# A change to a kernel

A Trainium2 kernel in Tile. Each change is traced through the code before it is run; then its result is given, and at the end why.

## The inputs

From the reference program:

~~~python
D_MODEL = 2048
BATCH = 1
SEQ = 256
DEPTH = 2
N_MEM = 256
GRID_W = 64
HEAD_DIM = 128
MIX_WIDTH = D_MODEL
MEM_HEADS = 4
MEM_WIDTH = MEM_HEADS * HEAD_DIM
TOK_WIDTH = MIX_WIDTH - MEM_WIDTH
CHUNK = 128
A_GROUPS = TOK_WIDTH // HEAD_DIM
A_GROUP_DIM = HEAD_DIM
Q_HEADS = TOK_WIDTH // HEAD_DIM
KV_HEADS = 4
Q_PER_KV = Q_HEADS // KV_HEADS
KV_WIDTH = KV_HEADS * HEAD_DIM
Q_BLOCK = 128
ROPE_THETA = 10000.0
ROPE_PAIRS = HEAD_DIM // 4
D_FF = ((8 * D_MODEL // 3 + 255) // 256) * 256
N_MIXERS = 2
N_A = (DEPTH + 1) // 2
N_B = DEPTH // 2
EPS = 1e-6
kernel_name = "hybrid_gmlp_axial_gqa_memory_encoder"
_drawn_inputs = setup_inputs
def setup_inputs(seed: int = 0) -> dict:
    key = jax.random.key(seed)
    ks = jax.random.split(key, 20)
    f32 = jnp.float32
    def nrm(k, shape, fan_in):
        return jax.random.normal(k, shape, f32) * (fan_in ** -0.5)
    def gain(k, shape):
        return 1.0 + 0.02 * jax.random.normal(k, shape, f32)
    return {
        "x": jax.random.normal(ks[0], (BATCH, SEQ, D_MODEL), f32),
        "mem": jax.random.normal(ks[1], (BATCH, N_MEM, D_MODEL), f32),
        "g_mix": gain(ks[2], (DEPTH, D_MODEL)),
        "g_ffn": gain(ks[3], (DEPTH, D_MODEL)),
        "w_in_a": nrm(ks[4], (N_A, D_MODEL, 2 * TOK_WIDTH + MEM_WIDTH), D_MODEL),
        "g_v_a": gain(ks[5], (N_A, TOK_WIDTH)),
        "w_spatial": nrm(ks[6], (N_A, A_GROUPS, CHUNK, CHUNK), CHUNK),
        "b_spatial": 0.02 * jax.random.normal(ks[7], (N_A, A_GROUPS, CHUNK), f32),
        "w_in_b": nrm(ks[8], (N_B, D_MODEL, TOK_WIDTH + 2 * KV_WIDTH + MEM_WIDTH), D_MODEL),
        "g_q_b": gain(ks[9], (N_B, HEAD_DIM)),
        "g_k_b": gain(ks[10], (N_B, HEAD_DIM)),
        "g_mem": gain(ks[11], (DEPTH, D_MODEL)),
        "w_mem_kv": nrm(ks[12], (DEPTH, D_MODEL, 2 * MEM_WIDTH), D_MODEL),
        "g_mq": gain(ks[13], (DEPTH, HEAD_DIM)),
        "g_mk": gain(ks[14], (DEPTH, HEAD_DIM)),
        "w_out": nrm(ks[15], (DEPTH, MIX_WIDTH, D_MODEL), MIX_WIDTH),
        "w_gate_up": nrm(ks[16], (DEPTH, D_MODEL, 2 * D_FF), D_MODEL),
        "w_down": nrm(ks[17], (DEPTH, D_FF, D_MODEL), D_FF),
    }
def setup_inputs(seed=0):
    import zlib
    import numpy as np
    out = dict(_drawn_inputs(seed))
    spreads = {}
    factors = {'g_mix': 3.162,
     'g_ffn': 3.025,
     'g_v_a': 4.681,
     'b_spatial': 4.845,
     'g_q_b': 8.0,
     'g_k_b': 8.0,
     'g_mem': 8.0,
     'g_mq': 8.0,
     'g_mk': 8.0}
    for name, (base, spread) in spreads.items():
        noise = np.random.default_rng([zlib.crc32(name.encode()), seed]).standard_normal(out[name].shape)
        drawn = base * np.exp(spread * noise) if base else spread * noise
        out[name] = __import__('jax').numpy.asarray(drawn.astype(out[name].dtype))
    for name, factor in factors.items():
        out[name] = (out[name] * factor).astype(out[name].dtype)
    return out
~~~

## The kernel

This version passes the check below.

~~~python
from contextlib import ExitStack
import numpy as np
import concourse.bass as bass
import concourse.tile as tile
from concourse import mybir
from concourse.masks import make_identity
from concourse._compat import with_exitstack
F32 = mybir.dt.float32
F32R = mybir.dt.float32r
U16 = mybir.dt.uint16
AF = mybir.ActivationFunctionType
ALU = mybir.AluOpType
AX = mybir.AxisListType
P = 128
D = 2048
S = 256
DEPTH = 2
HD = 128
TOK = 1536
MEMW = 512
DFF = 5632
GRID_W = 64
ROPE_THETA = 10000.0
EPS = 1e-6
NB = 512
NT = S // P
KD = D // P
KC2 = 2
KC4 = 4
MIX_TILES = 36
FFN_TILES = 26
W_TILES = 3
RAW_TILES = 4
KC3 = 3
class Parts:
    def __init__(self):
        self.ap, self.whole = {}, {}
    def put(self, kc, t, hi, lo):
        self.ap[kc, t] = (hi, lo)
    def get(self, kc, t):
        return self.ap[kc, t]
@with_exitstack
def encoder(ctx: ExitStack, tc: tile.TileContext, x, mem, g_mix, g_ffn, w_in_a, g_v_a, w_spatial, b_spatial,
            w_in_b, g_q_b, g_k_b, g_mem, w_mem_kv, g_mq, g_mk, w_out, w_gate_up, w_down, rope_c, rope_s, out):
    nc = tc.nc
    PS = bass.MemoryType.PSUM
    const = ctx.enter_context(tc.tile_pool(name="const", bufs=1))
    xp = ctx.enter_context(tc.tile_pool(name="xp", bufs=1))
    hp = ctx.enter_context(tc.tile_pool(name="hp", bufs=16))
    wp = ctx.enter_context(tc.tile_pool(name="wp", bufs=W_TILES))
    kp = ctx.enter_context(tc.tile_pool(name="kp", bufs=2))
    sp = ctx.enter_context(tc.tile_pool(name="sp", bufs=4))
    dram = ctx.enter_context(tc.tile_pool(name="dram", bufs=1, space=bass.MemoryType.DRAM))
    psa = ctx.enter_context(tc.tile_pool(name="psa", bufs=4, space=PS))
    psm = ctx.enter_context(tc.tile_pool(name="psm", bufs=4, space=PS))
    room = {}
    uid = [0]
    def nm(s):
        uid[0] += 1
        return f"{s}_{uid[0]}"
    def big(dt=F32, shape=None):
        return room["p"].tile(shape or [P, NB], dt, tag="a", name=nm("a"))
    def small(n, long=False):
        return sp.tile([P, n], F32, tag=f"{'r' if long else 's'}{n}", name=nm(f"s{n}"), bufs=8 if long else 6)
    def misc():
        return psm.tile([P, NB], F32, tag="m", name=nm("m"))
    def v4(a):
        return a.rearrange("p (c n) -> p c n", n=P)
    def bcast4(col):
        return col.unsqueeze(2).to_broadcast([P, 4, P])
    junk = kp.tile([P, 2 * P], F32, name="junk", bufs=1)
    clock = [0]
    queue = []
    def later(delay, fn):
        queue.append((clock[0] + delay, len(queue), fn))
    def tick():
        clock[0] += 1
        run_due(clock[0])
    def run_due(until):
        while True:
            due = sorted(q for q in queue if q is not None and q[0] <= until)
            if not due:
                return
            queue[due[0][1]] = None
            due[0][2]()
    def flush():
        run_due(1 << 30)
    ident = const.tile([P, P], F32, name="ident")
    make_identity(nc, ident)
    mhalf = const.tile([P, 8], F32, name="mhalf")
    nc.gpsimd.memset(mhalf, -0.5)
    X = [[xp.tile([P, NB], F32, name=f"x_{t}_{j}") for j in range(4)] for t in range(NT)]
    def load_x(t, j):
        nc.sync.dma_start(X[t][j], x[0, t * P:(t + 1) * P, j * NB:(j + 1) * NB])
    gst, gcol = {}, {}
    def load_gain(kind, g, tile):
        gst[kind] = tile
        nc.scalar.dma_start(gst[kind], g.rearrange("l (c p) -> (l c) p", p=P))
    def gain_columns(kind):
        gcol[kind] = const.tile([P, 32], F32, name=f"gcol_{kind}")
        gps = misc()
        nc.tensor.transpose(gps[:, :32], gst[kind], ident[:32, :32])
        nc.vector.tensor_copy(gcol[kind], gps[:, :32])
    def gslice(kind, l):
        return gcol[kind][:, 16 * l:16 * l + 16]
    load_gain("mix", g_mix, kp.tile([32, P], F32, tag="sg", name="gst_mix", bufs=2))
    nc.scalar.activation(junk[:, :8], mhalf, AF.Square)
    load_x(0, 0)
    gain_columns("mix")
    bcol = const.tile([P, 12], F32, name="bcol")
    ghead, rope_t = {}, {}
    def load_tables(l):
        names = [(f"mq{l}", g_mq[l], True), (f"mk{l}", g_mk[l], False)]
        if l:
            names += [("q", g_q_b[0], True), ("k", g_k_b[0], False)]
            r = big()
            for i, (key, src) in enumerate((("c", rope_c), ("s", rope_s))):
                rope_t[key] = v4(r)[:, NT * i:NT * i + NT]
                nc.gpsimd.dma_start(rope_t[key], src.rearrange("(t p) d -> p t d", p=P))
        t = big()
        for i, (key, src, query) in enumerate(names):
            ghead[key] = t[:, i * P:(i + 1) * P]
            nc.gpsimd.dma_start(ghead[key], src.partition_broadcast(P))
            if query:
                nc.gpsimd.tensor_scalar(ghead[key], ghead[key], HD ** -0.5, 0.0, ALU.mult, ALU.add)
    def load_rest_of_constants():
        t = big()
        load_gain("mem", g_mem, t[:32, :P])
        load_gain("ffn", g_ffn, t[:32, P:2 * P])
        gst["bias"] = t[:12, 2 * P:3 * P]
        nc.scalar.dma_start(gst["bias"], b_spatial[0])
    def columns():
        gain_columns("mem")
        gain_columns("ffn")
        bps = misc()
        nc.tensor.transpose(bps[:, :12], gst["bias"], ident[:12, :12])
        nc.vector.tensor_copy(bcol, bps[:, :12])
    def rsqrt_mean(ss, n, width, r=None):
        m = small(n)
        nc.gpsimd.tensor_scalar(m, ss, 1.0 / width, EPS, ALU.mult, ALU.add)
        if r is None:
            r = small(n, long=True)
        nc.gpsimd.tensor_tensor(r, m, mhalf[:, :n], ALU.pow)
        return r
    def split(src, shape):
        hi = big(F32R, shape)
        lo = big(F32R, shape)
        nc.scalar.copy(hi, src)
        nc.vector.tensor_tensor(lo, src, hi.bitcast(F32), ALU.subtract)
        return hi, lo
    def matmul3(out, a, b, start, stop):
        nc.tensor.matmul(out, lhsT=a[0], rhs=b[0], start=start, stop=False)
        nc.tensor.matmul(out, lhsT=a[1], rhs=b[0], start=False, stop=False)
        nc.tensor.matmul(out, lhsT=a[0], rhs=b[1], start=False, stop=stop)
    def transpose4(src, dst):
        for c in range(4):
            nc.tensor.transpose(dst[:, c * P:(c + 1) * P], src[:, c * P:(c + 1) * P], ident)
    def turned(src, ticks, then):
        a, b = big(F32, [P, 4, P]), big(F32, [P, 4, P])
        planes, back = [i.bitcast(U16).rearrange("p c n -> p (c n)") for i in (a, b)]
        nc.scalar.copy(planes.rearrange("p (h n) -> p h n", h=2), src.bitcast(U16).rearrange("p (n h) -> p h n", h=2))
        nc.scalar.dma_start_transpose(back.rearrange("p (c n) -> p c n", n=P), planes)
        def finish():
            nc.scalar.copy(planes.rearrange("p (n h) -> p n h", h=2), back.rearrange("p (h n) -> p n h", h=2))
            then(a)
        later(ticks, finish)
    def square_sum(src, out):
        for i in range(2):
            nc.scalar.activation(junk, src[:, 2 * P * i:2 * P * (i + 1)], AF.Square, accum_out=out[:, i:i + 1])
    def norm_piece(src, t, j, g, parts, keep):
        tp = misc()
        transpose4(src, tp)
        gained(tp, t, j, g, parts, keep)
        return tp
    def kept(dt, shape):
        return hp.tile(shape, dt, tag="h", name=nm("h"))
    def gained(tp, t, j, g, parts, keep):
        hi = keep(F32R, [P, 4, P])
        lo = keep(F32R, [P, 4, P])
        for c in range(4):
            gc = g[:, 4 * j + c:4 * j + c + 1]
            nc.scalar.activation(hi[:, c, :], v4(tp)[:, c, :], AF.Copy, scale=gc)
            nc.vector.scalar_tensor_tensor(lo[:, c, :], v4(tp)[:, c, :], gc, hi[:, c, :].bitcast(F32), ALU.mult,
                                           ALU.subtract)
            parts.put(4 * j + c, t, hi[:, c, :], lo[:, c, :])
        parts.whole[j, t] = hi, lo
    class Norm:
        def __init__(self):
            self.ss = [small(8, long=True) for _ in range(NT)]
        def add(self, src, t, j):
            square_sum(src, self.ss[t][:, 2 * j:2 * j + 2])
        def finish(self, out=(None, None)):
            self.r = []
            for t in range(NT):
                tot = small(1)
                nc.vector.tensor_reduce(tot, self.ss[t], AX.X, ALU.add)
                self.r.append(rsqrt_mean(tot, 1, D, out[t]))
    def halves(raw, n, step=KC4):
        hi = wp.tile([P, KC4, NB], F32R, tag="whi", name=nm("whi"))[:, :n]
        lo = wp.tile([P, KC4, NB], F32R, tag="wlo", name=nm("wlo"))[:, :n]
        for c in range(0, n, step):
            cut = slice(c, min(c + step, n))
            nc.scalar.copy(hi[:, cut], raw[:, cut])
            nc.vector.tensor_tensor(lo[:, cut], raw[:, cut], hi[:, cut].bitcast(F32), ALU.subtract)
        return [(hi[:, c, :], lo[:, c, :]) for c in range(n)]
    class Linear:
        def __init__(self, parts, w, n0, nk=KD):
            self.parts, self.w, self.n0, self.left, self.first, self.raw = parts, w, n0, nk, True, {}
            self.acc = [psa.tile([P, NB], F32, tag="acc", name=nm("acc")) for _ in range(NT)]
        def fetch(self, k0, n):
            raw = wp.tile([P, KC4, NB], F32, tag="raw", name=nm("raw"), bufs=RAW_TILES)
            src = self.w[k0 * P:(k0 + n) * P, self.n0:self.n0 + NB]
            nc.sync.dma_start(raw[:, :n], src.rearrange("(c p) n -> p c n", p=P))
            self.raw[k0] = raw
        def run(self, units):
            for k0, n in units:
                if k0 not in self.raw:
                    self.fetch(k0, n)
                raw = self.raw.pop(k0)
                parts = halves(raw[:, :n], n, KC2)
                for s in range(0, n, KC2):
                    m = min(KC2, n - s)
                    self.left -= m
                    for t in range(NT):
                        for c in range(m):
                            matmul3(self.acc[t], self.parts.get(k0 + s + c, t), parts[s + c],
                                    self.first and c == 0, self.left == 0 and c == m - 1)
                    self.first = False
                    tick()
            return self.acc
    kd = [(k, KC4) for k in range(0, KD, KC4)]
    def linear(parts, w, n0, units=kd, nk=KD):
        return Linear(parts, w, n0, nk).run(units)
    def activation_sums(a0, a1):
        q = big(F32, [P, 4, P])
        nc.vector.tensor_tensor(q[:, 0], a1[:, 0], a1[:, 1], ALU.subtract)
        nc.vector.tensor_tensor(q[:, 2], a1[:, 0], a0[:, 0], ALU.subtract)
        nc.vector.tensor_tensor(q[:, 1], a0[:, 0], q[:, 0], ALU.subtract)
        nc.vector.tensor_tensor(q[:, 3], a0[:, 1], q[:, 1], ALU.subtract)
        hi, lo = split(q, [P, 4, P])
        return [(hi[:, i, :], lo[:, i, :]) for i in range(4)]
    class Pair:
        def __init__(self, parts, sums, w, na, nb, order, fast, into=None):
            self.parts, self.sums, self.w, self.na, self.nb, self.into = parts, sums, w, na, nb, into
            self.bank, self.part, self.ready = {}, {}, {}
            self.order, self.fast = order, fast
            some = [i for i in order if i in fast]
            many = len(order) - len(some)
            self.of = {1: len(some), 5: len(some), 6: len(some), 7: len(some), 8: 2 * many}
            self.most = len(some) + 2 * many
            self.inmost = some[-1] if some else None
            self.out = into
        def run(self, follow=None):
            for n, i in enumerate(self.order):
                self.prepare(i)
                if n + 1 < len(self.order):
                    self.prepare(self.order[n + 1])
                elif follow:
                    follow.prepare(follow.order[0])
                (self.seven if i in self.fast else self.eight)(i, *self.ready.pop(i))
                if i == self.inmost:
                    self.inner()
        def prepare(self, i):
            if i in self.ready:
                return
            raw = self.fetch(i)
            self.ready[i] = (raw,)
            if i in self.fast:
                T = room["p"].tile([P, KC3, NB], F32, tag="T", name=nm("T"), bufs=2)
                nc.vector.tensor_tensor(raw[:, 0], raw[:, 0], raw[:, 1], ALU.add)
                nc.vector.tensor_tensor(T[:, 0], raw[:, 0], raw[:, 3], ALU.add)
                nc.vector.tensor_tensor(T[:, 1], T[:, 0], raw[:, 1], ALU.subtract)
                nc.vector.tensor_tensor(T[:, 2], T[:, 0], raw[:, 2], ALU.add)
                self.ready[i] = raw, T
        def fetch(self, i):
            raw = wp.tile([P, KC4, NB], F32, tag="raw", name=nm("raw"), bufs=RAW_TILES)
            rows = slice(2 * i * P, (2 * i + 2) * P)
            for cut, n0 in ((slice(1, 3), self.na), (slice(0, 4, 3), self.nb)):
                nc.sync.dma_start(raw[:, cut], self.w[rows, n0:n0 + NB].rearrange("(c p) n -> p c n", p=P))
            return raw
        def add(self, name, a, b):
            if name not in self.bank:
                self.bank[name] = misc() if name in (1, 5, 6, 7) else psa.tile([P, NB], F32, tag="acc", name=nm("acc"))
                self.part[name] = 0
            self.part[name] += 1
            matmul3(self.bank[name], a, b, self.part[name] == 1, self.part[name] == self.of.get(name, self.most))
        def seven(self, i, raw, T):
            t1, w00, w10, w11 = halves(raw, KC4)
            t2, t3, t4 = halves(T, KC3)
            get, (q5, s2, q7, q3) = self.parts.get, self.sums[i]
            k0, k1 = 2 * i, 2 * i + 1
            inner = [(1, get(k0, 0), w00), (5, q5, t1), (6, s2, t2), (7, q7, t3)]
            outer = [(2, get(k1, 0), w10), (3, q3, w11), (4, get(k1, 1), t4)]
            if self.bank:
                inner, outer = inner[:1] + outer[:2], inner[1:] + outer[2:]
            for some in (inner, outer):
                for name, a, b in some:
                    self.add(name, a, b)
                tick()
        def eight(self, i, raw):
            done = i == self.order[-1]
            w01, w00, w10, w11 = halves(raw, 4)
            get, k0, k1 = self.parts.get, 2 * i, 2 * i + 1
            for t, names in ((0, (2, 3)), (1, (4, 8))):
                for name, pair in zip(names, ((w00, w10), (w01, w11))):
                    self.add(name, get(k0, t), pair[0])
                    self.add(name, get(k1, t), pair[1])
                if done:
                    self.outer(t)
                tick()
        def inner(self):
            b, o = self.bank, self.into
            e, v, f, y = [room["p"].tile([P, NB], F32, tag=f"e{i}", name=nm("e"), bufs=1) for i in range(4)]
            nc.scalar.copy(e, b[1])
            nc.vector.tensor_tensor(v, b[6], e, ALU.subtract)
            nc.vector.tensor_tensor(f, b[5], v, ALU.add)
            nc.vector.tensor_tensor(v, b[7], v, ALU.add)
            nc.vector.tensor_tensor(y, b[7], f, ALU.add)
            if o:
                for (t, n), x, op in (((0, 0), e, ALU.add), ((0, 1), f, ALU.add), ((1, 0), v, ALU.subtract),
                                      ((1, 1), y, ALU.add)):
                    later(1 + 2 * t + n, lambda o=o[t][n], x=x, op=op: nc.vector.tensor_tensor(o, o, x, op))
            self.out = o or [[e, f], [v, y]]
        def outer(self, t):
            o = self.out
            for n, name in enumerate(((2, 3), (4, 8))[t]):
                op = ALU.subtract if name == 4 and not self.into else ALU.add
                nc.vector.tensor_tensor(o[t][n], self.bank[name], o[t][n], op)
    def head_norm(acc, r, gain, rope=False):
        ss = small(8)
        for t in range(NT):
            for h in range(4):
                hs = slice(h * P, (h + 1) * P)
                nc.scalar.activation(junk[:, :P], acc[t][:, hs], AF.Square, scale=r[t],
                                     accum_out=ss[:, 4 * t + h:4 * t + h + 1])
        rh = rsqrt_mean(ss, 8, HD)
        res = []
        for t in range(NT):
            rr = small(4)
            nc.vector.tensor_scalar(rr, rh[:, 4 * t:4 * t + 4], r[t], None, ALU.mult)
            qn = big()
            for h in range(4):
                hs = slice(h * P, (h + 1) * P)
                nc.vector.scalar_tensor_tensor(qn[:, hs], acc[t][:, hs], rr[:, h:h + 1], gain, ALU.mult, ALU.mult)
            if rope:
                q5 = qn.rearrange("p (n a h e) -> p n a h e", a=2, h=2, e=32)
                t1 = big()
                nc.vector.tensor_tensor(v4(t1), v4(qn), rope_t["c"][:, t, :].unsqueeze(1).to_broadcast([P, 4, P]), ALU.mult)
                t2 = big()
                t25 = t2.rearrange("p (n a h e) -> p n a h e", a=2, h=2, e=32)
                rs4 = rope_t["s"][:, t, :].rearrange("p (a h e) -> p a h e", h=2, e=32)
                for h in range(2):
                    nc.vector.tensor_tensor(t25[:, :, :, h, :], q5[:, :, :, 1 - h, :],
                                            rs4[:, :, h, :].unsqueeze(1).to_broadcast([P, 4, 2, 32]), ALU.mult)
                nc.vector.tensor_tensor(t1, t1, t2, ALU.add)
                qn = t1
            res.append(qn)
        return res
    def heads_T(qn):
        hi = [big(F32R, [P, 2, S]) for _ in range(2)]
        lo = [big(F32R, [P, 2, S]) for _ in range(2)]
        for t in range(NT):
            ts = slice(t * P, (t + 1) * P)
            tp = misc()
            transpose4(qn[t], tp)
            for pr in range(2):
                src = v4(tp)[:, 2 * pr:2 * pr + 2, :]
                nc.scalar.copy(hi[pr][:, :, ts], src)
                nc.vector.tensor_tensor(lo[pr][:, :, ts], src, hi[pr][:, :, ts].bitcast(F32), ALU.subtract)
        return hi, lo
    def attend(qn, waits, keys, values, kv_of, kc0, parts):
        st = {}
        def head(p, h):
            return p[0][h // 2][:, h % 2, :], p[1][h // 2][:, h % 2, :]
        def queries():
            st["qT"] = heads_T(qn)
        def scores(pr):
            for h in (2 * pr, 2 * pr + 1):
                kp_ = head(keys(), kv_of(h))
                qp_ = head(st["qT"], h)
                sc = misc()
                for t in range(NT):
                    ts = slice(t * P, (t + 1) * P)
                    matmul3(sc[:, t * S:(t + 1) * S], (qp_[0][:, ts], qp_[1][:, ts]), kp_, True, True)
                nmx = small(2)
                nc.vector.tensor_reduce(nmx, sc.rearrange("p (t k) -> p t k", t=NT), AX.X, ALU.max, negate=True)
                pe = big()
                sm = small(2)
                for t in range(NT):
                    nc.scalar.activation(pe[:, t * S:(t + 1) * S], sc[:, t * S:(t + 1) * S], AF.Exp,
                                         bias=nmx[:, t:t + 1], accum_out=sm[:, t:t + 1])
                rcp = small(2)
                nc.vector.reciprocal(rcp, sm)
                for t in range(NT):
                    nc.vector.tensor_scalar(pe[:, t * S:(t + 1) * S], pe[:, t * S:(t + 1) * S], rcp[:, t:t + 1], None,
                                            ALU.mult)
                st["p", h] = pe
        def turn(pr):
            for h in (2 * pr, 2 * pr + 1):
                pn = st["p", h]
                pt = misc()
                for t in range(NT):
                    for kc in range(2):
                        nc.tensor.transpose(pt[:, kc * S + t * P:kc * S + (t + 1) * P],
                                            pn[:, t * S + kc * P:t * S + (kc + 1) * P], ident)
                st["t", h] = split(pt, [P, NB])
        def weigh(pr):
            V = values()
            po = misc()
            for hh in range(2):
                h = 2 * pr + hh
                kv = kv_of(h)
                phi, plo = st["t", h]
                for kc in range(2):
                    vhi, vlo = V[kc]
                    vs, ks = slice(kv * P, (kv + 1) * P), slice(kc * S, (kc + 1) * S)
                    matmul3(po[:, hh * S:(hh + 1) * S], (vhi[:, vs], vlo[:, vs]), (phi[:, ks], plo[:, ks]),
                            kc == 0, kc == 1)
            hi, lo = split(po.rearrange("p (h s) -> p h s", h=2), [P, 2, S])
            for hh in range(2):
                for t in range(NT):
                    ts = slice(t * P, (t + 1) * P)
                    parts.put(kc0 + 2 * pr + hh, t, hi[:, hh, ts], lo[:, hh, ts])
        later(waits[0], queries)
        for wait, f in zip(waits[1:], (scores, turn, weigh)):
            for pr in range(2):
                later(wait + pr, lambda f=f, pr=pr: f(pr))
    def scaled(acc, r):
        res = []
        for t in range(NT):
            hi = big(F32R)
            lo = big(F32R)
            nc.scalar.activation(hi, acc[t], AF.Copy, scale=r[t])
            nc.vector.scalar_tensor_tensor(lo, acc[t], r[t], hi.bitcast(F32), ALU.mult, ALU.subtract)
            res.append((hi, lo))
        return res
    memT = [[dram.tile([P, NB], F32, name=f"memT_{t}_{j}") for j in range(4)] for t in range(NT)]
    mem_r = [const.tile([P, 1], F32, name=f"mem_r{t}") for t in range(NT)]
    class Memory:
        def __init__(self, l):
            self.l, self.parts, self.r = l, Parts(), mem_r
            if l == 0:
                self.norm = Norm()
        def prep(self, delay, apart):
            def load(j, t):
                m = big()
                src = memT[t][j] if self.l else mem[0, t * P:(t + 1) * P, j * NB:(j + 1) * NB]
                nc.gpsimd.dma_start(m, src)
                later(3, lambda: piece(m, j, t))
            def piece(m, j, t):
                g = gslice("mem", self.l)
                if self.l:
                    gained(m, t, j, g, self.parts, big)
                    return
                tp = norm_piece(m, t, j, g, self.parts, big)
                raw = big()
                nc.scalar.copy(raw, tp)
                nc.scalar.dma_start(memT[t][j], raw)
                self.norm.add(m, t, j)
                if (j, t) == (3, NT - 1):
                    self.norm.finish(self.r)
            for j in range(4):
                for t in range(NT):
                    later(delay + apart * (NT * j + t), lambda j=j, t=t: load(j, t))
        def keys(self):
            acc = linear(self.parts, w_mem_kv[self.l], 0)
            kn = head_norm(acc, self.r, ghead[f"mk{self.l}"])
            def turn():
                self.kT = heads_T(kn)
            later(4, turn)
        def values(self):
            self.V = scaled(linear(self.parts, w_mem_kv[self.l], NB), self.r)
        def attend(self, acc, r, parts):
            attend(head_norm(acc, r, ghead[f"mq{self.l}"]), (4, 13, 17, 19), lambda: self.kT, lambda: self.V, lambda h: h,
                   TOK // P, parts)
    def add_residual(acc, j, norm, g, parts, dma):
        def turn(t):
            if dma:
                turned(X[t][j], 2, lambda a: gained(a.rearrange("p c n -> p (c n)"), t, j, g, parts, kept))
            else:
                norm_piece(X[t][j], t, j, g, parts, kept)
            norm.add(X[t][j], t, j)
            if j == 3 and t == NT - 1:
                norm.finish()
        for t in range(NT):
            if acc:
                nc.vector.tensor_tensor(X[t][j], acc[t], X[t][j], ALU.add)
            later(1 + t, lambda t=t: turn(t))
    def residual_turns(j, norm, g, parts):
        add_residual(None, j, norm, g, parts, j < 2)
    hT = Parts()
    norm = Norm()
    for l in range(DEPTH):
        scope = ExitStack()
        room["p"] = scope.enter_context(tc.tile_pool(name=f"mix{l}", bufs=MIX_TILES, reuse_waits="tile"))
        cat = Parts()
        m = Memory(l)
        if l == 0:
            w = w_in_a[0]
            v = [[None] * 3 for _ in range(NT)]
            sb = [[None] * 3 for _ in range(NT)]
            ssv = [small(6, long=True) for _ in range(NT)]
            rv = [None] * NT
            wsT = [None] * 3
            gv = [None] * 3
            def load_spatial(i):
                a = big()
                nc.gpsimd.dma_start(v4(a), w_spatial[0, 4 * i:4 * i + 4].rearrange("g t s -> t g s"))
                gv[i] = big()
                nc.gpsimd.dma_start(gv[i], g_v_a[0, i * NB:(i + 1) * NB].partition_broadcast(P))
                later(2, lambda: turn_spatial(i, a))
            def turn_spatial(i, a):
                tp = misc()
                transpose4(a, tp)
                wsT[i] = big()
                nc.scalar.copy(wsT[i], tp)
            def gate_rms(t):
                tot = small(1)
                nc.vector.tensor_reduce(tot, ssv[t], AX.X, ALU.add)
                rv[t] = rsqrt_mean(tot, 1, TOK)
                for c in range(3):
                    nc.vector.scalar_tensor_tensor(v[t][c], v[t][c], rv[t], gv[c], ALU.mult, ALU.mult)
            def gate(t, c):
                sps = misc()
                for g in range(4):
                    gs = slice(g * P, (g + 1) * P)
                    nc.tensor.matmul(sps[:, gs], lhsT=wsT[c][:, gs], rhs=v[t][c][:, gs], start=True, stop=True)
                sb[t][c] = v[t][c]
                nc.vector.tensor_tensor(v4(sb[t][c]), v4(sps), bcast4(bcol[:, 4 * c:4 * c + 4]), ALU.add)
            def turn_u(us, t, c):
                tp = misc()
                transpose4(us, tp)
                hi, lo = split(v4(tp), [P, 4, P])
                for i in range(4):
                    cat.put(4 * c + i, t, hi[:, i, :], lo[:, i, :])
            def first_piece(j):
                for t in range(NT):
                    norm_piece(X[t][j], t, j, gslice("mix", 0), hT, kept)
            def first_squares(j):
                for t in range(NT):
                    norm.add(X[t][j], t, j)
            lin = Linear(hT, w, TOK)
            lin.fetch(0, 1)
            load_x(1, 0)
            lin.fetch(1, 1)
            first_piece(0)
            lin.run([(0, 1)])
            for t in range(NT):
                load_x(t, 1)
            lin.run([(1, 1), (2, 2)])
            first_piece(1)
            for j in range(1, 4):
                lin.run([(4 * j, KC2)])
                if j < 3:
                    for t in range(NT):
                        load_x(t, j + 1)
                lin.run([(4 * j + 2, KC2)])
                if j < 3:
                    first_piece(j + 1)
            for j in range(4):
                first_squares(j)
            load_rest_of_constants()
            load_tables(0)
            norm.finish()
            acc = lin.acc
            m.prep(1, 2)
            for i in range(3):
                later(10 + i, lambda i=i: load_spatial(i))
            later(0, columns)
            for c in range(3):
                if c:
                    acc = linear(hT, w, TOK + c * NB)
                for t in range(NT):
                    v[t][c] = big()
                    nc.scalar.activation(v[t][c], acc[t], AF.Gelu, scale=norm.r[t])
                    square_sum(v[t][c], ssv[t][:, 2 * c:2 * c + 2])
            for t in range(NT):
                gate_rms(t)
                for c in range(3):
                    later(3 + 3 * t + c, lambda t=t, c=c: gate(t, c))
            m.attend(linear(hT, w, 2 * TOK), norm.r, cat)
            m.keys()
            m.values()
            for c in range(3):
                acc = linear(hT, w, c * NB)
                for t in range(NT):
                    u = big()
                    nc.scalar.activation(u, acc[t], AF.Gelu, scale=norm.r[t])
                    nc.vector.tensor_tensor(u, u, sb[t][c], ALU.mult)
                    later(1 + t, lambda u=u, t=t, c=c: turn_u(u, t, c))
        else:
            w = w_in_b[0]
            own = {}
            load_tables(1)
            m.prep(20, 2)
            acc = linear(hT, w, TOK)
            kn = head_norm(acc, norm.r, ghead["k"], True)
            def turn_k(kn=kn):
                own["k"] = heads_T(kn)
            later(7, turn_k)
            own["v"] = scaled(linear(hT, w, TOK + MEMW), norm.r)
            for c in range(3):
                acc = linear(hT, w, c * NB)
                attend(head_norm(acc, norm.r, ghead["q"], True), (5, 6, 10, 13), lambda: own["k"], lambda: own["v"],
                       lambda h, c=c: (4 * c + h) // 3, 4 * c, cat)
            m.attend(linear(hT, w, TOK + 2 * MEMW), norm.r, cat)
            m.keys()
            m.values()
        hF = Parts()
        norm = Norm()
        units = kd if l else [(12, KC4), (0, KC4), (4, KC4), (8, KC4)]
        for j in range(4):
            add_residual(linear(cat, w_out[l], j * NB, units), j, norm, gslice("ffn", l), hF, j < 3)
        room.pop("p")
        scope.close()
        scope = ExitStack()
        room["p"] = scope.enter_context(tc.tile_pool(name=f"ffn{l}", bufs=FFN_TILES, reuse_waits="tile"))
        sums = {}
        fast = (0, 1, 2)
        def feature_sums(i):
            j, c = i // 2, 2 * (i % 2)
            whole = []
            for t in range(NT):
                hi, lo = hF.whole[j, t]
                a = big(F32, [P, 2, P])
                nc.vector.tensor_tensor(a, hi[:, c:c + 2].bitcast(F32), lo[:, c:c + 2].bitcast(F32), ALU.add)
                whole.append(a)
            sums[i] = activation_sums(*whole)
        for i in fast:
            later(2 + 2 * i, lambda i=i: feature_sums(i))
        hT = Parts()
        next_norm = Norm()
        for chunk in (range(0, 4), range(4, 8), range(8, 11)):
            aT, aS, half = Parts(), {}, {}
            quick = [2 * f + 1 for f in chunk[:2 if chunk[-1] < 10 else l]]
            def turn_a(a, t, f, aT=aT, aS=aS, half=half, quick=quick):
                turned(a, 2, lambda whole: split_a(whole, t, f, aT, aS, half, quick))
            def split_a(whole, t, f, aT, aS, half, quick):
                i = 2 * f + 1
                if i in quick:
                    half[i, t] = big(F32, [P, 2, P])
                    nc.scalar.copy(half[i, t], whole[:, 2:4])
                    if t == NT - 1:
                        aS[i] = activation_sums(half[i, 0], half[i, 1])
                hi, lo = split(whole, [P, 4, P])
                for i in range(4):
                    aT.put(4 * f + i, t, hi[:, i, :], lo[:, i, :])
            pairs = {}
            for f in chunk:
                order, some = ((3, 4, 5, 0, 6, 1, 7, 2), 2) if f == 0 else ((0, 3, 1, 4, 2, 5, 6, 7), 3)
                pairs[f] = Pair(hF, sums, w_gate_up[l], f * NB, DFF + f * NB, order, fast[:some])
            for f, g in pairs.items():
                g.run(pairs.get(f + 1))
                for t in range(NT):
                    a = kp.tile([P, NB], F32, tag="sg", name=nm("sg"), bufs=2)
                    nc.scalar.activation(a, g.out[t][0], AF.Silu, scale=norm.r[t])
                    nc.vector.scalar_tensor_tensor(a, g.out[t][1], norm.r[t], a, ALU.mult, ALU.mult)
                    later(3 + t if f == chunk[-1] else 12 + t, lambda a=a, t=t, f=f: turn_a(a, t, f))
            last = chunk[-1] == 10
            every = [2 * f + c for f in chunk for c in range(2)]
            slow = [i for i in every if i not in quick]
            pairs = []
            for jj in range(2):
                order = list(slow)
                for n, i in enumerate(quick):
                    order.insert(2 * n + (2 if last else 0), i)
                into = [[X[t][2 * jj + n] for n in range(2)] for t in range(NT)]
                pairs.append(Pair(aT, aS, w_down[l], 2 * jj * NB, (2 * jj + 1) * NB, order, quick, into))
            for jj, g in enumerate(pairs):
                g.run(None if jj else pairs[1])
                for j in (2 * jj, 2 * jj + 1):
                    if last and l < DEPTH - 1:
                        residual_turns(j, next_norm, gslice("mix", l + 1), hT)
                    elif last:
                        for t in range(NT):
                            parts = 2 if j == 3 and t == NT - 1 else 1
                            for i in range(parts):
                                cs = slice(i * NB // parts, (i + 1) * NB // parts)
                                eng = nc.scalar if i else nc.sync
                                eng.dma_start(out[0, t * P:(t + 1) * P, j * NB + cs.start:j * NB + cs.stop],
                                              X[t][j][:, cs])
        norm = next_norm
        room.pop("p")
        scope.close()
    flush()
def rope_tables():
    n = HD // 4
    rows, cols = np.divmod(np.arange(S), GRID_W)
    freqs = np.float32(ROPE_THETA) ** (-np.arange(n, dtype=np.float32) / np.float32(n))
    ar = rows.astype(np.float32)[:, None] * freqs
    ac = cols.astype(np.float32)[:, None] * freqs
    c = np.concatenate([np.cos(ar), np.cos(ar), np.cos(ac), np.cos(ac)], axis=-1)
    s = np.concatenate([-np.sin(ar), np.sin(ar), -np.sin(ac), np.sin(ac)], axis=-1)
    return c.astype(np.float32), s.astype(np.float32)
_INS = ["x", "mem", "g_mix", "g_ffn", "w_in_a", "g_v_a", "w_spatial", "b_spatial", "w_in_b", "g_q_b", "g_k_b",
        "g_mem", "w_mem_kv", "g_mq", "g_mk", "w_out", "w_gate_up", "w_down"]
def kernel(**inputs):
    import concourse.bacc as bacc
    from concourse.bass_utils import run_bass_kernel_spmd
    nc = bacc.Bacc("TRN2", target_bir_lowering=False, num_devices=1)
    given = {name: np.ascontiguousarray(inputs[name]) for name in _INS}
    given["rope_c"], given["rope_s"] = rope_tables()
    arrays, args = {}, []
    for name, a in given.items():
        arrays[f"in_{name}"] = a
        args.append(nc.dram_tensor(f"in_{name}", a.shape, mybir.dt.from_np(a.dtype), kind="ExternalInput").ap())
    args.append(nc.dram_tensor("out_0", (1, S, D), F32, kind="ExternalOutput").ap())
    with tile.TileContext(nc, schedule_with_timeline_sim=True) as tc:
        encoder(tc, *args)
    res = run_bass_kernel_spmd(nc, [arrays], core_ids=[0])
    return res.results[0]["out_0"]
~~~

## The check

Each version is built for the chip and then run in the instruction-level simulator with its race detector on. The run must end, and the outputs must be finite and agree with the reference within bounds. A version can fail by a data race, a semaphore race, a deadlock, NaN or inf, wrong values, a read of memory that it has not written, or a refusal by the build. The simulator fills memory that was never written with NaN and refuses most reads of bytes that still belong to an earlier tile. Tile gives a tile its slot at its first write; tiles of one tag take their slots in the order in which the code first writes them, while other ready work may be reordered; a deadlock over slots is found when the kernel is built. The race detector takes semaphore waits and drains, with what follows from them, as order. Queue order serves between TensorE's matmuls and transposes, except in the row-tile case below; on another engine it does not order a compute instruction's write after an earlier compute instruction's read, whatever the distance. It also counts as data races, when nothing orders them, two engines on one PSUM bank and 32-partition quadrant, reads included; two matmuls from different row tiles of one tiling mode into one bank and quadrant; and two Pool instructions in which different Q7 cores both read or both write the same 16 partitions, the cores being counted from each operand's start partition. A wait on an engine's compute instruction covers its earlier compute instructions. Most reads of SBUF or PSUM bytes last written under another tensor's name are refused, padding included.

## Change 1, to the kernel above

~~~diff
--- before.py
+++ after.py
@@ -278,12 +278,20 @@
             for cut, n0 in ((slice(1, 3), self.na), (slice(0, 4, 3), self.nb)):
                 nc.sync.dma_start(raw[:, cut], self.w[rows, n0:n0 + NB].rearrange("(c p) n -> p c n", p=P))
             return raw
-        def add(self, name, a, b):
-            if name not in self.bank:
-                self.bank[name] = misc() if name in (1, 5, 6, 7) else psa.tile([P, NB], F32, tag="acc", name=nm("acc"))
-                self.part[name] = 0
-            self.part[name] += 1
-            matmul3(self.bank[name], a, b, self.part[name] == 1, self.part[name] == self.of.get(name, self.most))
+        def add(self, products):
+            ends = []
+            for name, a, b in products:
+                if name not in self.bank:
+                    self.bank[name] = (misc() if name in (1, 5, 6, 7)
+                                       else psa.tile([P, NB], F32, tag="acc", name=nm("acc")))
+                    self.part[name] = 0
+                self.part[name] += 1
+                ends.append((self.part[name] == 1, self.part[name] == self.of.get(name, self.most)))
+            for (name, a, b), (start, _) in zip(products, ends):
+                nc.tensor.matmul(self.bank[name], lhsT=a[0], rhs=b[0], start=start, stop=False)
+                nc.tensor.matmul(self.bank[name], lhsT=a[1], rhs=b[0], start=False, stop=False)
+            for (name, a, b), (_, stop) in zip(products, ends):
+                nc.tensor.matmul(self.bank[name], lhsT=a[0], rhs=b[1], start=False, stop=stop)
         def seven(self, i, raw, T):
             t1, w00, w10, w11 = halves(raw, KC4)
             t2, t3, t4 = halves(T, KC3)
@@ -294,8 +302,7 @@
             if self.bank:
                 inner, outer = inner[:1] + outer[:2], inner[1:] + outer[2:]
             for some in (inner, outer):
-                for name, a, b in some:
-                    self.add(name, a, b)
+                self.add(some)
                 tick()
         def eight(self, i, raw):
             done = i == self.order[-1]
@@ -303,8 +310,8 @@
             get, k0, k1 = self.parts.get, 2 * i, 2 * i + 1
             for t, names in ((0, (2, 3)), (1, (4, 8))):
                 for name, pair in zip(names, ((w00, w10), (w01, w11))):
-                    self.add(name, get(k0, t), pair[0])
-                    self.add(name, get(k1, t), pair[1])
+                    self.add([(name, get(k0, t), pair[0])])
+                    self.add([(name, get(k1, t), pair[1])])
                 if done:
                     self.outer(t)
                 tick()
@@ -650,7 +657,8 @@
                 order, some = ((3, 4, 5, 0, 6, 1, 7, 2), 2) if f == 0 else ((0, 3, 1, 4, 2, 5, 6, 7), 3)
                 pairs[f] = Pair(hF, sums, w_gate_up[l], f * NB, DFF + f * NB, order, fast[:some])
             for f, g in pairs.items():
-                g.run(pairs.get(f + 1))
+                with tc.manual_schedule(engines={mybir.EngineType.PE}):
+                    g.run(pairs.get(f + 1))
                 for t in range(NT):
                     a = kp.tile([P, NB], F32, tag="sg", name=nm("sg"), bufs=2)
                     nc.scalar.activation(a, g.out[t][0], AF.Silu, scale=norm.r[t])
@@ -667,7 +675,8 @@
                 into = [[X[t][2 * jj + n] for n in range(2)] for t in range(NT)]
                 pairs.append(Pair(aT, aS, w_down[l], 2 * jj * NB, (2 * jj + 1) * NB, order, quick, into))
             for jj, g in enumerate(pairs):
-                g.run(None if jj else pairs[1])
+                with tc.manual_schedule(engines={mybir.EngineType.PE}):
+                    g.run(None if jj else pairs[1])
                 for j in (2 * jj, 2 * jj + 1):
                     if last and l < DEPTH - 1:
                         residual_turns(j, next_norm, gslice("mix", l + 1), hT)
~~~

### Trace

1. The hunks, in order.
 - `add(self, products)`: takes a list of `(name, a, b)`. It opens banks (tag "m" in `psm`, tag "acc" in `psa`), records start/stop flags in `ends`, issues two matmuls per product, then a second loop issues the third (`a[0]` by `b[1]`).
 - `seven`: passes each list `some` whole to `add`.
 - `eight`: passes one-element lists.
 - gate/up loop: `g.run(...)` goes under `tc.manual_schedule(engines={mybir.EngineType.PE})`.
 - down loop: the same wrapper. No pool, tag, shape or DMA changes.

2. Arguments of `add`. `seven` gives lists of triples; `eight` gives `[(name, get(k0, t), pair[0])]`, where `get` returns `(hi, lo)` and `pair[0]` is a `(hi, lo)` view. `zip(products, ends)` runs over equal lengths because `ends` gets one entry per product. Are any other calls of `add` left with the old signature? Inside `Pair` there are only these; `Norm.add` is another class, called as `norm.add(src, t, j)`. Closed.

3. Can two products of one list share a name, so that a stop precedes a later matmul or `start` is given twice? First seven: `inner` holds 1, 5, 6, 7 and `outer` holds 2, 3, 4. With banks already open the right side of the assignment is evaluated first: `inner[:1] + outer[:2]` gives 1, 2, 3 and `inner[1:] + outer[2:]` gives 5, 6, 7, 4. All names are distinct in each list. In `eight` two products of one name go in two calls, so `part` rises between them. Closed.

4. Flags by hand. For f = 1, order (0, 3, 1, 4, 2, 5, 6, 7), fast (0, 1, 2): `some` has 3, `many` is 5, `most` is 13, and `of[8]` is 10.
 - First trip i = 0: banks 1, 5, 6, 7 at part 1 give start True on the first matmul, stop False. Then 2, 3, 4 at part 1 also start.
 - i = 3 (eight): names 2, 3, 4 go to parts 2 and 3; name 8 opens at part 1 with start, then reaches 2.
 - i = 2, the last fast trip: bank 1 is at part 3 = `of[1]`, so stop falls on the third matmul, in the second loop. 5, 6, 7 do likewise.
 - i = 7: 2, 3, 4 reach 13 and 8 reaches 10; stop is on the third matmul.
 For f = 0, order (3, 4, 5, 0, 6, 1, 7, 2), `some` is 2 and `many` is 6: `most` is 14, bank 1 stops at 2. The last item, 2, runs as `eight`, so `done` holds. Closed.

5. Does opening several groups at once let one `start` clear another's bits? The Trainium skill's PSUM page says a `first_mm` matmul clears the whole 2 KiB bank in the quadrants it writes. Each name is a separate `[P, NB]` fp32 tile, 512 × 4 = 2048 bytes, exactly one bank. 1, 5, 6, 7 fill the four `psm` slots and 2, 3, 4, 8 the four `psa` slots: eight banks in all. Interleaving therefore crosses no zero region. Closed by the `[P, NB]` shapes.

6. Does the changed order alter the value? Per product the three terms remain hi·hi, lo·hi, hi·lo, all before the next product into that bank. Within a bank the sequence is the same as with `matmul3`. Values are unaffected.

7. Operands. The new loops use `lhsT=a[0]`, `a[1]` and `rhs=b[0]`, `b[1]`, the same F32R views `matmul3` took, SBUF in and PSUM out. The writers are `halves`, `split` and `activation_sums`, all traced earlier. No narrow PSUM write and no new dtype appear.

8. Allocation order inside `add`. Four `misc()` calls now come before any write, but slots go at first writes, which occur 1, 5, 6, 7 in the first loop, as before. Does a third matmul, delayed to the second loop, hold up a slot another needs? All banks of one list stay open beyond that list in any case (1, 5, 6, 7 live until `inner`). No slot demand is added.

9. Weight slots. `seven` calls `halves(raw, KC4)` and `halves(T, KC3)`: two "whi" and two "wlo" tiles out of three. Their TensorE readers all lie in the two lists of the same `seven`. The next trip's halves come after those readers in code order, so one trip needs two slots. `prepare(order[n + 1])` uses "raw" (4) and "T" (2), at most two items ahead in use. Program order on TensorE can therefore release them.

10. Now the manual order. What it does inside the builder is not shown; the name and argument say that TensorE follows code order within the block. Question: was any TensorE reordering needed to avoid a slot cycle? The danger is a "m" tile asked for by a ticked function while 1, 5, 6, 7 hold all four "m" slots: a transpose placed between would wait for `inner`, which would wait for matmuls behind that transpose.

11. Which ticked functions in the FFN use `misc`? `turn_a` goes through `turned`, a DMA transpose with ACT copies. `split_a`, `feature_sums` and `activation_sums` are ACT and Vector. `residual_turns` for j = 0, 1 passes `j < 2` as dma. What remains is the last `add_residual` of `w_out`, j = 3 with `dma` False: `later(1 + t, ...)` runs `norm_piece` at ticks 1 and 2.

12. Where do those ticks fall? In the first `Pair`, f = 0, whose order starts 3, 4, 5, all `eight`. Ticks 1 and 2 come during item 3. Names 2, 3, 4, 8 use `psa`; no "m" bank is open. The first `seven`, item 0, starts after tick 6. The transposes get their "m" slots, and `gained` plus `nc.vector`/ACT reads free them before banks 1, 5, 6, 7 are needed. The same order holds for l = 1. No cycle here.

13. The j = 2, 3 turns after `pairs[1]` in layer 0: `later(1 + t)` is queued after `g.run` returned, so they run at ticks of layer 1's `linear`, outside any `Pair`. Attention functions use `misc`, but their results go into `cat`, which `w_out` reads before the FFN starts. Closed.

14. Crossing from pair to pair in code order. Pair f + 1 opens 1, 5, 6, 7 after `inner` of f, whose Vector and ACT reads depend only on TensorE work earlier in code. Its `psa` banks wait for `outer(0)` and `outer(1)` of f, likewise earlier. For the down pairs, `into` is X, and the `later` additions run at ticks; `outer` adds commute with them and Tile orders both on X. In layer 0's last chunk `quick` is empty, `inmost` is None and `out` is `into`. No later TensorE instruction is needed by an earlier one.

15. Data availability at the last gate's activations. For chunk 0, f = 3 turns at ticks 3 and 4 and its finish comes at 5 and 6; the down order is 1, 0, 3, 2, 4, 5, 6, 7, so items 6 and 7 come after tick 12. The functions are emitted before the matmuls that read them, and they need no TensorE work. Number and places of `tick()` are unchanged: two per `seven`, two per `eight`. "a" slot demand is unchanged in count; the pool's slots are released by readers in code order, and the matmuls that hold them cannot run past the `psa` banks of the preceding pair anyway.

16. Races. Semaphores still come from Tile. Reads of PSUM by ACT and Vector follow the last matmul of each bank, now in the second loop; `inner` and `outer` are traced after it. All matmuls in `add` take stationary operands of 128 partitions, so no row-tile mix occurs. Different banks between engines leave no collision.

17. Weighing. The riskiest element is fixed code order on TensorE with four "m" slots full between the first `seven` and `inner`; order `(3, 4, 5, 0, ...)` for f = 0 closes it, by placing both leftover turns ahead of the first `seven`. The context manager's own behaviour is not shown, which leaves some doubt over a build refusal or deadlock. The forecast is a pass.

Verdict before the run: it passes the check (chance of passing: 80 in 100).

### Result

The version deadlocked.

~~~text
DeadlockException: Deadlock detected!
Tile a_711_4218 (needed by I-4220, InstTensorTensor from kernel.py::149) is waiting for a slot of tag 'a' of pool 'ffn0' (bufs=26); all of that tag's slots are held by a_457_2837, a_458_2838, a_465_2881, a_466_2882, a_474_2930, a_475_2931, a_553_3385, a_554_3386, a_561_3423, a_562_3424, a_563_3427, a_564_3428, a_613_3712, a_614_3713, a_621_3750, a_622_3751, a_623_3754, a_624_3755, a_672_4037, a_673_4038, a_676_4060, a_677_4061, a_701_4175, a_708_4200, a_709_4201, a_710_4217.
Tile whi_735_4408 (needed by I-4410, InstTensorCopy from kernel.py::203) is waiting for a slot of tag 'whi' of pool 'wp' (bufs=3); all of that tag's slots are held by whi_726_4330, whi_730_4366, whi_733_4404.
Tile raw_761_4551 (needed by I-4552, InstDMACopy from kernel.py::279) is waiting for a slot of tag 'raw' of pool 'wp' (bufs=4); all of that tag's slots are held by raw_732_4401, raw_744_4440, raw_749_4477, raw_758_4518.
If the tiles on a line above must be live at the same time, raise bufs= for their tag or give some of them another tag.
  line 717, in kernel: with tile.TileContext(nc, schedule_with_timeline_sim=True) as tc:
~~~

## Trying a fix

The message has 26 "a" slots full while `split` needs a_711, the `lo` of f = 3, t = 1. From the code: six hold `sums`, six each f = 0 and f = 1 (`hi`, `lo`, `aS`), four f = 2, and a_708 to a_710 f = 3; a_701 is the source `whole`. That makes 27 with a_711. Freeing `aS[1]` needs `pairs[1]`'s first item. The wrapper round the down `g.run` holds TensorE to code order within each pair: in `pairs[0]` item 7's t = 0 products stay behind item 6's t = 1 products, which read a_711, so `outer(0)` does not free banks 2 and 3, which that first item needs; formerly TensorE could go ahead. The whi and raw waits follow. A repair can take one tile off the peak. A 27th slot adds 2 KiB where a count leaves under 1 KiB. `finish` can write to "sg", whose sources are already copied; this mends chunk 1 too.

~~~diff
--- before.py
+++ after.py
@@ -162,6 +162,8 @@
         nc.scalar.dma_start_transpose(back.rearrange("p (c n) -> p c n", n=P), planes)
         def finish():
-            nc.scalar.copy(planes.rearrange("p (n h) -> p n h", h=2), back.rearrange("p (h n) -> p n h", h=2))
-            then(a)
+            whole = kp.tile([P, 4, P], F32, tag="sg", name=nm("sg"), bufs=2)
+            flat = whole.bitcast(U16).rearrange("p c n -> p (c n)")
+            nc.scalar.copy(flat.rearrange("p (n h) -> p n h", h=2), back.rearrange("p (h n) -> p n h", h=2))
+            then(whole)
         later(ticks, finish)
     def square_sum(src, out):
~~~

At f = 3 the pool then needs 22 + 4 tiles, exactly 26, and `back` is released without a new "a" slot. The "sg" order is two sources, two wholes, then the next sources; each waits only for reads earlier in code, and its 2 KiB slots keep their size. The new risk is a tight pool, the shared tag also serving residual turns, and a second cycle under the fixed TensorE order. The count favours a pass. Chance of passing: 82 in 100.

The patched version passed the check.

The run confirms that one tile less on the "a" peak is enough under the fixed TensorE order in this build; it was not run on a chip. It cures the fault and keeps both wrappers and the whole change. Taking a tile off the peak is one kind of repair and not the only one: loosening the order on the down `g.run` would act on the other half of the cycle, but it would take back part of the change, and it was not run. The patch adds a wait: a copied-back tile takes one of only two "sg" slots, so the next gate's source waits until it has been split. Residual turns use the same line, so no other place needs mending.

## Why change 1 failed

The rule is Tile's: a slot returns only after its last reader, and tiles of one tag are first written in code order. If TensorE is held to code order, a tile whose last reader lies behind a waiting matmul cannot be released for the operand that this matmul needs.

The kernel before the change had the same 27 tiles in `FFN_TILES = 26`. Its likely protection was a free TensorE order; which reader freed a slot there is not shown.

On a chip. The build stops while the instructions are being ordered, so no program exists and nothing reaches a chip.

The trace in hindsight. Step 15 failed: "'a' slot demand is unchanged in count". An unchanged count says nothing about a pool with no room to spare. Adding 6 + 6 + 6 + 4 + 4 plus the live `whole` gives 27 against `FFN_TILES = 26`, before any run.

Its second reason, that matmuls "cannot run past the `psa` banks of the preceding pair anyway", does not hold. `outer(0)` frees banks 2 and 3 before `outer(1)` frees 4 and 8, so a free order can start `pairs[1]`'s 1, 2 and 3 while t = 1 still waits. The fixed order forbids that. Step 15's "they need no TensorE work" does not hold either: `split_a` needs an "a" slot, and the slots of `aT`, `aS` and `sums` return only after TensorE reads.

Step 14's "No later TensorE instruction is needed by an earlier one" was checked for PSUM tiles and X only; steps 10 to 13 asked only about "m" tiles. The releases of `aT` and `aS` lie in `pairs[1]`.

Step 9's whi count stands: the pass of the patched version leaves the three "whi" slots as they were.

Step 17 left a general doubt over a deadlock, but the only slots it named were the "m" slots.

Step 7's list of writers leaves out `gained`, which writes the parts in `hF` that the gate and up pairs read. This had no share in the deadlock.

To carry over. When a change pins one engine to code order, add up the live tiles of every tag whose releases depend on that engine, including the source still being read at the last write; a pool that is short by one may have been relying on reordering.
